# A change to a kernel

A Trainium2 kernel in raw Bass. Each change is traced through the code before it is run; then its result is given, and at the end why.

## The inputs

From the reference program:

~~~python
D_MODEL = 1024
BATCH = 1
SEQ = 256
DEPTH = 2
HEAD_DIM = D_MODEL // 8
DILATED_CONFIGS = ((128, 1), (512, 4), (2048, 16))
N_GROUPS = len(DILATED_CONFIGS)
N_SLOT_HEADS = 4
N_ATTN_HEADS = N_GROUPS * N_SLOT_HEADS
QKV_WIDTH = 3 * N_ATTN_HEADS * HEAD_DIM
ATTN_WIDTH = N_SLOT_HEADS * HEAD_DIM
N_MEM = 256
N_MEM_HEADS = 4
MEM_WIDTH = N_MEM_HEADS * HEAD_DIM
N_FOURIER_GROUPS = 4
FOURIER_GROUP_DIM = HEAD_DIM
FOURIER_WIDTH = N_FOURIER_GROUPS * FOURIER_GROUP_DIM
MIX_WIDTH = ATTN_WIDTH + MEM_WIDTH
D_FF = ((8 * D_MODEL // 3 + 255) // 256) * 256
N_EXPERTS = 8
TOP_K = 2
D_FF_EXPERT = 7 * D_MODEL // 2
ALPHA = (2.0 * DEPTH) ** 0.25
BETA = (8.0 * DEPTH) ** -0.25
LN_EPS = 1e-5
NEG_INF = -1e30
N_EVEN = (DEPTH + 1) // 2
N_ODD = DEPTH // 2
kernel_name = "hybrid_dilated_fourier_memory_moe_encoder"
~~~

The reference program's inputs, by name, type and shape:

~~~text
x: float32 [1, 256, 1024]
mem: float32 [1, 256, 1024]
a_w_in: float32 [1, 1024, 5120]
a_w_mem_kv: float32 [1, 1024, 1024]
a_w_out: float32 [1, 1024, 1024]
a_ln1_g: float32 [1, 1024]
a_ln1_b: float32 [1, 1024]
a_ffn_gate: float32 [1, 1024, 2816]
a_ffn_up: float32 [1, 1024, 2816]
a_ffn_down: float32 [1, 2816, 1024]
a_ln2_g: float32 [1, 1024]
a_ln2_b: float32 [1, 1024]
b_w_in: float32 [1, 1024, 1024]
b_fourier_g: float32 [1, 4, 128]
b_w_mem_kv: float32 [1, 1024, 1024]
b_w_out: float32 [1, 1024, 1024]
b_ln1_g: float32 [1, 1024]
b_ln1_b: float32 [1, 1024]
b_router_w: float32 [1, 1024, 8]
b_router_b: float32 [1, 8]
b_moe_gate: float32 [1, 8, 1024, 3584]
b_moe_up: float32 [1, 8, 1024, 3584]
b_moe_down: float32 [1, 8, 3584, 1024]
b_ln2_g: float32 [1, 1024]
b_ln2_b: float32 [1, 1024]
~~~

## The kernel

This version passes the check below. Parts that the changes do not touch are left out, as marked.

~~~python
import concourse.bass as bass
from concourse import mybir
from contextlib import ExitStack
def hybrid_encoder(nc, t):
    f32, f32r, i32 = mybir.dt.float32, mybir.dt.float32r, mybir.dt.int32
    ALU, ACT, AX = mybir.AluOpType, mybir.ActivationFunctionType, mybir.AxisListType
    P = 128
    _, S, D = t["x"].shape
    TT = S // P
    KC = D // P
    NM = t["mem"].shape[1]
    HD = D // 8
    NS = 4
    NG = 3
    AW = NS * HD
    FF = t["a_ffn_gate"].shape[2]
    NE, FE = t["b_moe_gate"].shape[1], t["b_moe_gate"].shape[3]
    PW = 512
    UNIT = 2048
    SCALE = float(HD) ** -0.5
# ... lines 21 to 23 left out
    NH = NG * NS
    assert (P, TT, KC, NM, AW) == (128, 2, 8, S, PW)
    PANEL = KC * PW // UNIT
    PROJ = t["a_w_in"].shape[2] // PW
    U_MEM_A = 0
    U_MEM_B = U_MEM_A + 2 * PANEL
    U_IN_A = U_MEM_B + 2 * PANEL
    U_OUT_A = U_IN_A + PROJ * PANEL
    U_FFN = U_OUT_A + 2 * PANEL
# ... lines 33 to 35 left out
    U_FFN_DOWN = U_FFN + FULL * 2 * PANEL + 2
    FCH = FF // P
    U_IN_B = U_FFN_DOWN + FCH // 2
    U_OUT_B = U_IN_B + 2 * PANEL
    U_MOE = U_OUT_B + 2 * PANEL
# ... lines 41 to 44 left out
    R = 6
    RD = 3
    CAP = P
    ctx = ExitStack()
    with ctx:
        base = (nc.sbuf_base + 31) // 32 * 32
        SLOT = UNIT * 4
        def at(name, shape, dt, off):
            return nc.alloc_sbuf_tensor_at(name, shape, dt, offset=base + off)
        RAW = at("RAW", [P, R, UNIT], f32, 0)
        HI = at("HI", [P, R, UNIT], f32r, R * SLOT)
        EXT = (R + RD) * SLOT
        EXT2 = EXT + RD * SLOT
        LOD = at("LOD", [P, RD, UNIT], f32r, EXT2)
        LOE = at("LOE", [P, RD, UNIT], f32r, EXT2 + RD * SLOT)
        REST0 = EXT2 + 2 * RD * SLOT
        EXTB = EXT2 + RD * SLOT
        QKT = at("QKT", [P, 2 * NH, S], f32, EXT)
# ... lines 63 to 79 stand in the diff
        MIXH = at("MIXH", [P, KC, S], f32r, REST0 + 8192)
        MIXL = at("MIXL", [P, KC, S], f32r, REST0 + 16384)
        M0 = REST0 + 24576
# ... lines 83 to 89 stand in the diff
        HB = at("HB", [P, TT, PW], f32, M0 + 12288)
        M1 = M0 + 16384
        QMT = at("QMT", [P, NS, S], f32, M1)
        KMT = [at("KMT0", [P, NS, S], f32, M1 + 4096), at("KMT1", [P, NS, S], f32, M1 + 8192)]
        VM = [at("VM0", [P, TT, PW], f32, M1 + 12288), at("VM1", [P, TT, PW], f32, M1 + 16384)]
        C0 = M1 + 20480
        IDN = at("IDN", [P, P], f32, C0)
        SM = at("SM", [P, 320], f32, C0 + 512)
        XG = at("XG", [P, TT, D], f32, REST0 + 8192)
        XEH = at("XEH", [P, KC, CAP], f32r, M0)
        XEL = at("XEL", [P, KC, CAP], f32r, M0 + 4096)
        ESIG = at("ESIG", [P, PW], f32, M0 + 8192)
        EH = at("EH", [P, PW], f32, M0 + 10240)
        EHTH = at("EHTH", [P, PW // P, CAP], f32r, M0 + 12288)
        EHTL = at("EHTL", [P, PW // P, CAP], f32r, M0 + 14336)
        YH = at("YH", [P, D], f32r, M1)
        YL = at("YL", [P, D], f32r, M1 + 4096)
        CURS = at("CURS", [P, TT, CAP], f32r, M1 + 8192)
# ... lines 108 to 111 left out
        RTL = at("RTL", [P, KC, S], f32r, M0 + 8192)
        RW = at("RW", [P, KC, NE], f32, M1)
        RWP = at("RWP", [P, KC, P], f32r, M1 + 4096)
        LT = at("LT", [2 * NE, S], f32, M1 + 8192)
# ... lines 116 to 125 left out
        CG = at("CG", [P, 1], f32, M1 + 12064)
        LNG4 = at("LNG4", [P, D], f32, M1 + 12288)
        LNB4 = at("LNB4", [P, D], f32, M1 + 16384)
        MX, NMX, SUM, RSUM = SM[:, 0:2], SM[:, 2:4], SM[:, 4:6], SM[:, 6:8]
        MXB, NMXB, SUMB, RSUMB = SM[:, 8:10], SM[:, 10:12], SM[:, 12:14], SM[:, 14:16]
# ... lines 131 to 133 left out
        FBN = SM[:, 72:120].rearrange("p (g s) -> p g s", g=8)
        FMV = SM[:, 120:136].rearrange("p (g s) -> p g s", g=8)
        FVE, FRS = SM[:, 136:144], SM[:, 144:152]
        PS = ctx.enter_context(nc.psum_tensor("PS", [P, 8, PW], f32))
# ... lines 138 to 142 left out
        used = sem("used")
        x_in, mem_in, idn_in, mask_in = sem("x_in"), sem("mem_in"), sem("idn_in"), sem("mask_in")
        ln_in, b_in, r_in, ln4_in, out_done = sem("ln_in"), sem("b_in"), sem("r_in"), sem("ln4_in"), sem("out_done")
        tp_done = sem("tp_done")
        th_done = sem("th_done")
        tp_free = sem("tp_free")
        pan_free = sem("pan_free")
        sc_done, sc_free, mx_done, ex_done = sem("sc_done"), sem("sc_free"), sem("mx_done"), sem("ex_done")
        pn_done, ptp_done, pt_done = sem("pn_done"), sem("ptp_done"), sem("pt_done")
        o_done, oh_done, ol_done = sem("o_done"), sem("oh_done"), sem("ol_done")
# ... lines 153 to 155 left out
        fa_done, fac_done = sem("fa_done"), sem("fac_done")
        xs_done, rw_done, lg_done = sem("xs_done"), sem("rw_done"), sem("lg_done")
# ... lines 158 to 165 left out
        fyh_done, fyl_done, fscat_done = sem("fyh_done"), sem("fyl_done"), sem("fscat_done")
        shift_done = sem("shift_done")
        v_chain = sem("v_chain")
        block = ctx.enter_context(nc.Block())
        def rows(w, k0, k1, c0, cn):
# ... lines 171 to 184 stand in the diff
            dense_units.append(rows(w[0], 0, KC, FULL * PW, REST))
        for n in range(FCH // 2):
# ... lines 187 to 194 stand in the diff
                w = t["b_moe_down"][0, e, bass.ds(p * PW + h * 2 * P, 2 * P), :]
                return w.rearrange("(c p) n -> p c n", p=P)
            w = t["b_moe_gate" if kind == "gate" else "b_moe_up"]
            return w[0, e, 4 * h * P:(4 * h + 4) * P, bass.ds(p * PW, PW)].rearrange("(c p) n -> p c n", p=P)
# ... lines 199 to 206 left out
        F_MEM, F_X = 0, 4
        F_K = 8
# ... lines 209 to 216 left out
        def fill_view(f, dst):
            c, w = dst.shape[1], dst.shape[2]
            return fbank(f)[:, 0:c * w].rearrange("p (c w) -> p c w", w=w)
        KPAN = {0: (0, KMT[0]), 2: (1, KMT[1])}
        for n in range(6):
# ... lines 222 to 240 stand in the diff
                sp.dma_start(RAW[:, u % R].rearrange("p (c n) -> p c n", c=c), src).then_inc(raw_in[u % R], 16)
            def load(ub, kind, e, p, h, o):
                sp.wait_ge(lo_done, ub + (o - R + 1))
                s, _turn = slot_of(o)
                c = 2 if kind == "down" else 4
                sp.dma_start(RAW[:, s].rearrange("p (c n) -> p c n", c=c),
                             expert_unit(kind, e, p, h)).then_inc(raw_in[s], 16)
# ... lines 248 to 261 left out
            sp.wait_ge(route_done, 1)
            n_pass = sp.value_load(NP_[0:1, 0:1], min_val=1, max_val=2)
            with sp.If(n_pass > 1):
                with sp.Fori(0, NE) as e:
# ... lines 266 to 277 stand in the diff
            for k, (g, b, s, n) in enumerate(norms):
                gp.wait_ge(s, n)
                gp.dma_start(LNG[:, :], t[g][0].partition_broadcast(P)).then_inc(ln_in, 16)
                gp.dma_start(LNB[:, :], t[b][0].partition_broadcast(P)).then_inc(ln_in, 16)
                if k == 1:
                    gp.wait_ge(x_done, 4)
                    gp.dma_start(DFTP[:, :, :], t["c_dftp"]).then_inc(b_in, 16)
                    gp.dma_start(DFTC[:, :, :], t["c_dftc"]).then_inc(b_in, 16)
# ... lines 286 to 295 left out
        def _(act):
            def hi(u):
                act.wait_ge(raw_in[u % R], 16 * (u // R + 1))
                if u >= RD:
                    act.wait_ge(used, u - RD + 1)
                nc.scalar.activation(HI[:, u % RD], RAW[:, u % R], ACT.Copy).then_inc(hi_done, 1)
            def hi_fill(f, dst):
                act.wait_ge(tp_done, f + 1)
                nc.scalar.activation(dst, fill_view(f, dst), ACT.Copy).then_inc(th_done, 1)
            def hi_fills(f0, dst):
                for j in range(2 * TT):
                    tt, k = divmod(j, 2)
                    hi_fill(f0 + j, dst[:, 4 * k:4 * k + 4, tt * P:(tt + 1) * P])
            def panel_out(n, dst, lo_bank):
                u = 2 * n if n < PAN_B else U_IN_B + 2 * (n - PAN_B)
                act.wait_ge(used, u + PANEL)
# ... lines 312 to 343 stand in the diff
            def hi_first(o):
                s, turn = slot_of(o)
                act.wait_ge(raw_in[s], turn * 16)
                nc.scalar.activation(HI[:, split_slot(o)], RAW[:, s], ACT.Copy).then_inc(hi_done, 1)
# ... lines 348 to 365 stand in the diff
            def sigmoids(p, w):
                act.wait_ge(used, U_FFN + 4 * p + (2 if p < FULL else 1))
                if p > 0:
                    act.wait_ge(h_done, p)
# ... lines 370 to 385 left out
            hi(U_FFN_DOWN + 2)
            hi(U_FFN_DOWN + 3)
            hidden_hi(FULL, 2)
            for u in range(U_FFN_DOWN + 4, U_IN_B + RD):
# ... lines 390 to 415 stand in the diff
            act.wait_ge(used, U_MOE)
            hi_first(RD)
            deviations(2)
            hi_first(RD + 1)
            hi_fills(F_X3, RTH)
            hi_first(RD + 2)
            act.wait_ge(x_done, 6)
            nc.scalar.activation(X[:, :, :], XG[:, :, :], ACT.Copy, scale=ALPHA).then_inc(xs_done, 1)
            act.wait_ge(le_done, 1)
            nc.scalar.activation(RS[:, 3], RS[:, 3], ACT.Exp).then_inc(ex8_done, 1)
# ... lines 426 to 435 left out
            def y_hi(done):
                for half in range(2):
                    nc.scalar.activation(YH[:, half * PW:(half + 1) * PW], PS[:, 2 + half], ACT.Copy,
                                         scale=CG[:, 0:1]).then_inc(done, 1)
# ... lines 440 to 494 left out
        def _(dve):
            chain = [0]
            def link(ins):
                mark(ins)
                settle()
            def mark(ins):
                chain[0] += 1
                ins.then_inc(v_chain, 1)
            def settle(n=None):
                dve.wait_ge(v_chain, chain[0] if n is None else n)
            def lo(u):
                dve.wait_ge(hi_done, u + 1)
                nc.vector.tensor_tensor(LOD[:, u % RD], RAW[:, u % R], HI[:, u % RD].bitcast(f32),
                                        ALU.subtract).then_inc(lo_done, 1)
            def lo_fills(f0, hi_t, lo_t, k0=0, c=4, n=2 * TT):
                for j in range(n):
                    tt, k = divmod(j, 2) if n == 2 * TT else (j, k0)
                    f = f0 + j
                    s0 = next(b for b in sorted(TH, reverse=True) if b <= f)
                    sl = (slice(None), slice(4 * k, 4 * k + c), slice(tt * P, (tt + 1) * P))
                    dve.wait_ge(th_done, TH[s0] + f - s0 + 1)
                    nc.vector.tensor_tensor(lo_t[sl], fill_view(f, lo_t[sl]), hi_t[sl].bitcast(f32),
                                            ALU.subtract).then_inc(tp_free, 1)
            def transposed_panel(f0, dst):
                for b in range(2):
# ... lines 520 to 579 stand in the diff
                dve.wait_ge(used, units)
                for tt in range(TT):
                    x = X[:, tt, half * PW:(half + 1) * PW]
                    mark(nc.vector.scalar_tensor_tensor(out=x, in0=x, scalar=ALPHA, in1=PS[:, half_bank(half, tt)],
                                                        op0=ALU.mult, op1=ALU.add))
                for tt in range(TT):
                    settle(chain[0] - TT + 1)
                    stats(tt, half)
            def norm(k, gain, bias, dst):
# ... lines 589 to 594 left out
                for tt in range(TT):
                    mark(nc.vector.scalar_tensor_tensor(out=X[:, tt, :], in0=X[:, tt, :], scalar=MV[:, tt, 0:1],
                                                        in1=gain[:, :], op0=ALU.subtract, op1=ALU.mult))
                    if tt == 0:
                        dve.wait_ge(sd_done, k + 1)
                        link(nc.vector.reciprocal(RSTD, RSTD))
                for tt in range(TT):
                    settle()
                    nc.vector.scalar_tensor_tensor(out=dst[:, tt, :], in0=X[:, tt, :], scalar=RSTD[:, tt:tt + 1],
                                                   in1=bias[:, :], op0=ALU.mult, op1=ALU.add).then_inc(x_done, 1)
# ... lines 605 to 624 stand in the diff
            lo_fills(F_X1, XTH, XTL)
            def gated(p, w):
                dve.wait_ge(sig_done, TT * (p + 1))
                nc.vector.tensor_tensor(SIG[:, :, 0:w], PS[:, 0:2, 0:w], SIG[:, :, 0:w], ALU.mult).then_inc(gs_done, 1)
            def hidden(p, w):
                dve.wait_ge(used, U_FFN + 4 * p + (4 if p < FULL else 2))
# ... lines 631 to 633 left out
                nc.vector.tensor_tensor(HB[:, :, 0:w], PS[:, 2:4, 0:w], SIG[:, :, 0:w], ALU.mult).then_inc(h_done, 1)
# ... lines 635 to 653 left out
            for u in range(U_FFN_DOWN + 4, U_IN_B + 2):
                lo(u)
            for half in range(2):
                residual(half, U_IN_B)
# ... lines 658 to 693 stand in the diff
            link(nc.vector.memset(POSC[:, :, 0, :], -1.0))
            nc.vector.memset(POSC[:, :, 1, :], 0.0).then_inc(acc_done, 4)
            dve.wait_ge(acc_done, 4)
            lo_first(RD)
            logit, rank, sel, ex, top = (RS[:, i] for i in (0, 1, 2, 3, 4))
            dve.wait_ge(lg_done, 1)
            nc.vector.tensor_copy(LT[:, :], PS[0:2 * NE, 0, 0:S]).then_inc(lt_done, 1)
# ... lines 701 to 843 left out
        def _(pe):
# ... lines 845 to 848 left out
            def fills(f0, src, n=2 * TT):
                for j in range(n):
                    tt, k = divmod(j, 2)
                    fill(f0 + j, [src[:, tt, (4 * k + i) * P:(4 * k + i + 1) * P] for i in range(4)])
# ... lines 853 to 861 left out
            def unit(u, xh, xl, k0, c, banks, first, last):
                w = UNIT // c
                n = w // len(banks)
                wh = HI[:, u % RD].rearrange("p (c n) -> p c n", c=c)
                wl = LOD[:, u % RD].rearrange("p (c n) -> p c n", c=c)
                pe.wait_ge(lo_done, u + 1)
                for i in range(c):
                    for half in range(len(banks)):
                        for tt in range(TT):
                            tok, col = slice(tt * P, (tt + 1) * P), slice(half * n, (half + 1) * n)
                            ins = three(PS[:, banks[half] + tt, 0:n], xh[:, k0 + i, tok], xl[:, k0 + i, tok],
                                        wh[:, i, col], wl[:, i, col], first and i == 0, last and i == c - 1)
                ins.then_inc(used, 1)
            def first_panel(u, f0, src, n_norm, bank, xh=XTH, xl=XTL):
# ... lines 876 to 882 left out
                for tt in range(TT):
                    pe.wait_ge(tp_free, f0 + 2 * tt + 2)
                    tok = slice(tt * P, (tt + 1) * P)
                    for c in range(KC):
                        h, i = divmod(c, 4)
                        wh = HI[:, (u + h) % RD].rearrange("p (c n) -> p c n", c=4)[:, i, :]
                        wl = LOD[:, (u + h) % RD].rearrange("p (c n) -> p c n", c=4)[:, i, :]
                        ins = three(PS[:, bank + tt], xh[:, c, tok], xl[:, c, tok], wh, wl, c == 0, c == KC - 1)
                        if tt == TT - 1 and i == 3:
                            ins.then_inc(used, 1)
# ... lines 893 to 951 stand in the diff
                    pe.wait_ge(pan_free, n - 1)
# ... lines 953 to 969 stand in the diff
                    fill(F_H + 2 * p + tt, [HB[:, tt, i * P:(i + 1) * P] for i in range(c)])
            for p in range(FULL):
                if p > 0:
                    pe.wait_ge(gs_done, p)
# ... lines 974 to 994 left out
            for g in range(NS):
                if g == 2:
                    pe.wait_ge(pan_free, PAN_B + 2)
                for tt in range(TT):
                    last = nc.tensor.matmul(PS[:, g], UF[:, tt, g * HD:(g + 1) * HD], DFTP[:, tt, :],
                                            start=(tt == 0), stop=(tt == TT - 1))
                last.then_inc(fa_done, 1)
# ... lines 1002 to 1020 stand in the diff
            for c in range(KC):
                nc.tensor.matmul(PS[:, 0, 0:S], RWP[:, c, :], RTH[:, c, :], start=(c == 0), stop=False)
                last = nc.tensor.matmul(PS[:, 0, 0:S], RWP[:, c, :], RTL[:, c, :], start=False, stop=(c == KC - 1))
            last.then_inc(lg_done, 1)
            pe.wait_ge(lt_done, 1)
            for tt in range(TT):
                last = nc.tensor.transpose(PS[:, 1, tt * 2 * NE:(tt + 1) * 2 * NE], LT[:, tt * P:(tt + 1) * P],
                                           IDN[0:2 * NE, 0:2 * NE])
            last.then_inc(ltt_done, 1)
# ... lines 1030 to 1039 left out
            def gather(cur):
                pe.wait_ge(cur_done, cur)
                for c in range(KC):
                    for tt in range(TT):
                        last = nc.tensor.matmul(PS[:, 5 + c // 4, (c % 4) * P:(c % 4 + 1) * P],
# ... lines 1045 to 1048 left out
            def scatter(done):
                for i in range(4):
                    tt, half = divmod(i, 2)
# ... lines 1052 to 1137 left out
            pe.wait_ge(fyl_done, 2)
            scatter(fscat_done)
def _constants(shapes):
    import numpy as np
    s, p = shapes["x"][1], 128
# ... lines 1143 to 1155 stand in the diff
    norm = 1.0 / np.sqrt(s * hd)
    dftc = np.stack([np.cos(cang) * norm, -np.sin(cang) * norm], 1).astype(np.float32)
    idx = np.arange(p)
    tri = (idx[:, None] < idx[None, :]).astype(np.float32)
    e = np.arange(8)
# ... lines 1161 to 1185 left out
~~~

## The check

Each version is built for the chip and then run in the instruction-level simulator with its race detector on. The run must end, and the outputs must be finite and agree with the reference within bounds. A version can fail by a data race, a semaphore race, a deadlock, NaN or inf, wrong values, a read of memory that it has not written, or a refusal by the build. The simulator fills memory that was never written with NaN and refuses most reads of bytes that still belong to an earlier tile.

## Change 1, to the kernel above

~~~diff
--- before.py
+++ after.py
@@ -63,17 +63,17 @@
         V = at("V", [P, TT, NG * AW], f32, EXTB)
         TAIL = EXTB + TT * NG * AW * 4
         STG = at("STG", [P, 2, TT, PW], f32, TAIL)
-        PT = at("PT", [P, NG * TT, S], f32, TAIL)
-        MASK = at("MASK", [P, TT, NG, S], f32, TAIL + 6144)
+        PT = at("PT", [P, 8, P], f32, TAIL)
+        MASK = at("MASK", [P, TT, PW], f32, TAIL + 8192)
         HTH = at("HTH", [P, FCH, S], f32r, EXT)
         HTL = at("HTL", [P, FCH, S], f32r, EXTB)
         UF = at("UF", [P, TT, PW], f32, EXT)
         DFTP = at("DFTP", [P, TT, 2 * S], f32, EXT + 4096)
         DFTC = at("DFTC", [P, 2, P], f32, EXT + 8192)
-        FA = at("FA", [P, 2, 2 * S], f32, EXT + 9216)
-        FG = at("FG", [P, AW], f32, EXT + 13312)
-        STGB = at("STGB", [P, TT, PW], f32, EXTB)
-        PTB = at("PTB", [P, TT, S], f32, EXTB + 4096)
+        FA = at("FA", [P, NS, 2 * S], f32, EXT + 9216)
+        FG = at("FG", [P, AW], f32, EXT + 17408)
+        STGB = at("STGB", [P, TT, PW], f32, EXTB + 2 * SLOT)
+        PTB = at("PTB", [P, 4, P], f32, EXTB + 2 * SLOT + 4096)
         X = at("X", [P, TT, D], f32, REST0)
         XTH = at("XTH", [P, KC, S], f32r, REST0 + 8192)
         XTL = at("XTL", [P, KC, S], f32r, REST0 + 16384)
@@ -83,7 +83,7 @@
         MEMX = at("MEMX", [P, TT, D], f32, RD * 0 + EXT)
         MTH = at("MTH", [P, KC, S], f32r, M0)
         MTL = at("MTL", [P, KC, S], f32r, M0 + 8192)
-        PR = at("PR", [P, 2, TT, NG * S], f32, M0)
+        PR = at("PR", [P, 2, TT, PW], f32, M0)
         LNG = at("LNG", [P, D], f32, M0)
         LNB = at("LNB", [P, D], f32, M0 + 4096)
         SIG = at("SIG", [P, TT, PW], f32, M0 + 8192)
@@ -171,14 +171,15 @@
             return w[k0 * P:k1 * P, bass.ds(c0, cn)].rearrange("(c p) n -> p c n", p=P)
         def panel_units(w, c0):
             return [rows(w, 4 * h, 4 * h + 4, c0, PW) for h in range(PANEL)]
+        def out_units(w):
+            return [rows(w, 4 * h, 4 * h + 4, n * PW, PW) for h in range(2) for n in range(2)]
         dense_units = []
         for w in (t["a_w_mem_kv"], t["b_w_mem_kv"]):
             for n in range(2):
                 dense_units += panel_units(w[0], n * PW)
         for n in range(PROJ):
             dense_units += panel_units(t["a_w_in"][0], n * PW)
-        for n in range(2):
-            dense_units += panel_units(t["a_w_out"][0], n * PW)
+        dense_units += out_units(t["a_w_out"][0])
         for n in range(FULL):
             dense_units += panel_units(t["a_ffn_gate"][0], n * PW) + panel_units(t["a_ffn_up"][0], n * PW)
         for w in (t["a_ffn_gate"], t["a_ffn_up"]):
@@ -187,8 +188,7 @@
             dense_units.append(rows(t["a_ffn_down"][0], 2 * n, 2 * n + 2, 0, D))
         for n in range(2):
             dense_units += panel_units(t["b_w_in"][0], n * PW)
-        for n in range(2):
-            dense_units += panel_units(t["b_w_out"][0], n * PW)
+        dense_units += out_units(t["b_w_out"][0])
         assert len(dense_units) == U_MOE
         def expert_unit(kind, e, p, h):
             if kind == "down":
@@ -222,19 +222,48 @@
             KPAN[4 + n] = (2 + n, QKT[:, NS * n:NS * n + NS])
         KPAN[13] = (8, QMT)
         PAN_OUT_A, PAN_B, PAN_OUT_B = 14, 14, 16
-        JOBS = [("slot", h, h, NG) for h in range(NS)] + [("mem0", h, NS + h, 1) for h in range(NS)]
-        JOBS += [("mem1", h, NS + h, 1) for h in range(NS)]
+        JOBS = [("slot", h, h) for h in range(NS)] + [("mem0", h, NS + h) for h in range(NS)]
+        JOBS += [("mem1", h, NS + h) for h in range(NS)]
+        JOBS_A, JOBS_B = range(0, 2 * NS), range(2 * NS, 3 * NS)
+        def width(j):
+            return PW if JOBS[j][0] == "slot" else S
+        def blocks(j):
+            out = [(tt, kt * P) for kt in range(TT) for tt in range(TT)]
+            if JOBS[j][0] == "slot":
+                out += [(tt, grp * P) for grp in (2, 3) for tt in range(TT)]
+            return out
+        def score_bank(j, tt):
+            if j in JOBS_A:
+                return PS[:, 2 * (j % 2) + tt, 0:width(j)]
+            return PS[:, 4 + j % 2, tt * S:(tt + 1) * S]
+        def scores_of(j):
+            if j in JOBS_A:
+                return PS[:, 2 * (j % 2):2 * (j % 2) + 2, 0:width(j)]
+            return PS[:, 4 + j % 2].rearrange("p (t s) -> p t s", t=TT)
+        def prob_blocks(j):
+            if j in JOBS_A:
+                return PS[:, 4:6].rearrange("p b n -> p (b n)")[:, 0:len(blocks(j)) * P]
+            return PS[:, 6]
+        def prob_sbuf(j):
+            return (PT if j in JOBS_A else PTB)[:, 0:len(blocks(j)), :].rearrange("p b n -> p (b n)")
         O_FOURIER = 2 * NS
         def o_index(j):
             return j if j < O_FOURIER else j + NS
+        def out_bank(i):
+            if i < O_FOURIER:
+                return PS[:, 6 + i % 2, 0:S]
+            if i < O_FOURIER + NS:
+                return PS[:, i - O_FOURIER, 0:S]
+            return PS[:, 7, 0:S]
         def half_bank(half, tt):
             return half * 2 + tt
         @block.sync
         def _(sp):
             sp.dma_start(IDN[:, :], t["c_ident"]).then_inc(idn_in, 16)
-            sp.dma_start(MEMX[:, :, :], t["mem"][0].rearrange("(t p) d -> p t d", p=P)).then_inc(mem_in, 16)
-            sp.dma_start(X[:, :, :], t["x"][0].rearrange("(t p) d -> p t d", p=P)).then_inc(x_in, 16)
+            sp.dma_start(MEMX[:, :, :], t["mem"][0].rearrange("(p t) d -> p t d", t=TT)).then_inc(mem_in, 16)
             for u, src in enumerate(dense_units):
+                if u == 2:
+                    sp.dma_start(X[:, :, :], t["x"][0].rearrange("(p t) d -> p t d", t=TT)).then_inc(x_in, 16)
                 if u >= R:
                     sp.wait_ge(lo_done, u - R + 1)
                 c = src.shape[1]
@@ -266,12 +295,12 @@
                     expert(1, e)
             for tt in range(TT):
                 sp.wait_ge(x_done, 6 + tt + 1)
-                sp.dma_start(t["out"][0, tt * P:(tt + 1) * P, :], X[:, tt, :]).then_inc(out_done, 16)
+                sp.dma_start(t["out"][0].rearrange("(p t) d -> p t d", t=TT)[:, tt, :], X[:, tt, :]).then_inc(out_done, 16)
             sp.wait_ge(out_done, 16 * TT)
         @block.gpsimd
         def _(gp):
-            gp.wait_ge(tp_free, F_K + 2 * 8)
-            gp.dma_start(MASK[:, :, :, :], t["c_mask"]).then_inc(mask_in, 16)
+            gp.wait_ge(used, 4)
+            gp.dma_start(MASK[:, :, :], t["c_mask"]).then_inc(mask_in, 16)
             norms = [("a_ln1_g", "a_ln1_b", ol_done, 2 * NS),
                      ("a_ln2_g", "a_ln2_b", x_done, 2),
                      ("b_ln1_g", "b_ln1_b", ol_done, 4 * NS)]
@@ -312,32 +341,23 @@
                 if n in KPAN and KPAN[n][0] >= 2:
                     act.wait_ge(tp_done, F_K + 2 * (KPAN[n][0] - 1))
                 nc.scalar.activation(dst, PS[:, lo_bank:lo_bank + 2], ACT.Copy).then_inc(pan_free, 1)
-            def attention(jobs):
-                def exps(j):
-                    act.wait_ge(mx_done, j + 1)
-                    b, w = j % 2, JOBS[j][3] * S
-                    nmx, total = (NMX, SUM) if b == 0 else (NMXB, SUMB)
-                    for tt in range(TT):
-                        nc.scalar.activation(PR[:, b, tt, 0:w], PR[:, b, tt, 0:w], ACT.Exp, bias=nmx[:, tt:tt + 1],
-                                             scale=SCALE, accum_out=total[:, tt:tt + 1]).then_inc(ex_done, 1)
-                def probs_t(j):
-                    act.wait_ge(ptp_done, j + 1)
-                    if j > 0:
-                        act.wait_ge(o_done, o_index(j - 1) + 1)
-                    g = JOBS[j][3]
-                    dst = PTB if j >= O_FOURIER else PT
-                    nc.scalar.activation(dst[:, 0:g * TT, :].rearrange("p a s -> p (a s)"),
-                                         PS[:, 3:6].rearrange("p b n -> p (b n)")[:, 0:g * TT * S],
-                                         ACT.Copy).then_inc(pt_done, 1)
-                exps(jobs[0])
-                for j in jobs:
-                    probs_t(j)
-                    if j + 1 in jobs:
-                        exps(j + 1)
-                    mix_hi(o_index(j), JOBS[j][2])
+            def exps(j):
+                act.wait_ge(mx_done, j + 1)
+                b, w = j % 2, width(j)
+                nmx, total = (NMX, SUM) if b == 0 else (NMXB, SUMB)
+                for tt in range(TT):
+                    nc.scalar.activation(PR[:, b, tt, 0:w], PR[:, b, tt, 0:w], ACT.Exp, bias=nmx[:, tt:tt + 1],
+                                         scale=SCALE, accum_out=total[:, tt:tt + 1]).then_inc(ex_done, 1)
+            def probs_t(j):
+                act.wait_ge(ptp_done, j + 1)
+                if j > 0:
+                    act.wait_ge(o_done, o_index(j - 1) + 1)
+                nc.scalar.activation(prob_sbuf(j), prob_blocks(j), ACT.Copy).then_inc(pt_done, 1)
+            def job_hi(j):
+                mix_hi(o_index(j), JOBS[j][2])
             def mix_hi(i, chunk):
                 act.wait_ge(o_done, i + 1)
-                nc.scalar.activation(MIXH[:, chunk, :], PS[:, 6 + i % 2, 0:S], ACT.Copy).then_inc(oh_done, 1)
+                nc.scalar.activation(MIXH[:, chunk, :], out_bank(i), ACT.Copy).then_inc(oh_done, 1)
             def deviations(k):
                 act.wait_ge(var_done, k + 1)
                 nc.scalar.activation(RSTD, VE, ACT.Sqrt).then_inc(sd_done, 1)
@@ -348,18 +368,27 @@
             hi_fills(F_MEM, MTH)
             for u in range(RD):
                 hi(u)
-            hi_fills(F_X, XTH)
             for n in range(PAN_B):
                 hi(2 * n + 3)
                 hi(2 * n + 4)
+                if n == 0:
+                    hi_fills(F_X, XTH)
                 if n in KPAN:
                     panel_out(n, STG[:, KPAN[n][0] % 2], 2 * (n % 2))
                 elif n in (1, 3):
                     panel_out(n, VM[n // 2][:, :, :], 2 * (n % 2))
                 else:
                     panel_out(n, V[:, :, (n - 10) * PW:(n - 9) * PW], 2 * (n % 2))
-            attention(range(0, 2 * NS))
-            for u in range(U_OUT_A + RD, U_FFN + RD):
+            exps(0)
+            exps(1)
+            for j in JOBS_A:
+                probs_t(j)
+                job_hi(j)
+                if j + 2 in JOBS_A:
+                    exps(j + 2)
+                if j == JOBS_A[-2]:
+                    hi(U_OUT_A + RD)
+            for u in range(U_OUT_A + RD + 1, U_FFN + RD):
                 hi(u)
             deviations(0)
             hi_fills(F_X1, XTH)
@@ -390,26 +419,32 @@
                 hi(u)
             deviations(1)
             hi_fills(F_X2, XTH)
-            for u in (U_IN_B + 3, U_IN_B + 4):
-                hi(u)
+            hi(U_IN_B + 3)
             panel_out(PAN_B, UF[:, :, :], 0)
-            hi(U_IN_B + 5)
+            hi(U_IN_B + 4)
             act.wait_ge(fvar_done, 1)
             nc.scalar.activation(FRS, FVE, ACT.Sqrt).then_inc(fsd_done, 1)
+            hi(U_IN_B + 5)
             hi(U_IN_B + 6)
             panel_out(PAN_B + 1, STGB[:, :, :], 2)
             for g in range(NS):
                 act.wait_ge(fa_done, g + 1)
-                if g >= 2:
-                    act.wait_ge(o_done, O_FOURIER + g - 1)
-                nc.scalar.activation(FA[:, g % 2], PS[:, g], ACT.Copy).then_inc(fac_done, 1)
-                if g >= 1:
-                    mix_hi(O_FOURIER + g - 1, g - 1)
-            mix_hi(O_FOURIER + NS - 1, NS - 1)
-            attention(range(2 * NS, 3 * NS))
-            hi(U_MOE - 1)
-            for o in range(RD):
-                hi_first(o)
+                nc.scalar.activation(FA[:, g], PS[:, g], ACT.Copy).then_inc(fac_done, 1)
+            b0 = JOBS_B[0]
+            exps(b0)
+            for g in range(NS):
+                mix_hi(O_FOURIER + g, g)
+            exps(b0 + 1)
+            for j in JOBS_B:
+                probs_t(j)
+                job_hi(j)
+                if j + 2 in JOBS_B:
+                    exps(j + 2)
+                if j == b0:
+                    hi(U_MOE - 1)
+                elif j in (b0 + 1, b0 + 2):
+                    hi_first(j - b0 - 1)
+            hi_first(RD - 1)
             act.wait_ge(r_in, 80)
             act.wait_ge(rw_done, 1)
             nc.scalar.activation(RWP[:, :, 0:NE], RW[:, :, :], ACT.Copy).then_inc(rw_done, 1)
@@ -520,60 +555,43 @@
                     dve.wait_ge(tp_done, f0 + b + 1)
                     d = dst[:, 2 * b:2 * b + 2, :]
                     nc.vector.tensor_copy(d, fill_view(f0 + b, d)).then_inc(tp_free, 1)
-            def attention(jobs):
-                def scores(j):
-                    kind, h, _, g = JOBS[j]
-                    b = j % 2
-                    flat = PS[:, 0:3].rearrange("p b n -> p (b n)")
-                    dve.wait_ge(sc_done, j + 1)
-                    if j >= 2:
-                        dve.wait_ge(ptp_done, j - 1)
-                    if kind == "slot":
-                        if j == 0:
-                            dve.wait_ge(mask_in, 16)
-                        for i in range(NG):
-                            slope = 2.0 ** (-(i * NS + h + 1) * 8.0 / NH)
-                            ins = nc.vector.scalar_tensor_tensor(
-                                out=PR[:, b, :, i * S:(i + 1) * S], in0=MASK[:, :, i, :], scalar=slope / SCALE,
-                                in1=flat.rearrange("p (t g s) -> p t g s", t=TT, g=NG)[:, :, i, :],
-                                op0=ALU.mult, op1=ALU.add)
-                            link(ins) if i < NG - 1 else ins.then_inc(sc_free, 1)
-                    else:
-                        nc.vector.tensor_copy(PR[:, b, :, 0:S], flat[:, 0:TT * S].rearrange("p (t s) -> p t s", t=TT)
-                                              ).then_inc(sc_free, 1)
-                def maxima(j):
-                    b, w = j % 2, JOBS[j][3] * S
-                    mx, nmx = (MX, NMX) if b == 0 else (MXB, NMXB)
-                    dve.wait_ge(sc_free, j + 1)
-                    link(nc.vector.tensor_reduce(mx, PR[:, b, :, 0:w], AX.X, ALU.max))
-                    nc.vector.tensor_scalar(nmx, mx, -SCALE, None, ALU.mult).then_inc(mx_done, 1)
-                def normalise(j):
-                    b, w = j % 2, JOBS[j][3] * S
-                    total, r = (SUM, RSUM) if b == 0 else (SUMB, RSUMB)
-                    dve.wait_ge(ex_done, TT * (j + 1))
-                    link(nc.vector.reciprocal(r, total))
-                    for tt in range(TT):
-                        nc.vector.tensor_scalar(PR[:, b, tt, 0:w], PR[:, b, tt, 0:w], r[:, tt:tt + 1], None,
-                                                ALU.mult).then_inc(pn_done, 1)
-                scores(jobs[0])
-                maxima(jobs[0])
-                for j in jobs:
-                    if j + 1 in jobs:
-                        scores(j + 1)
-                    normalise(j)
-                    if j + 1 in jobs:
-                        maxima(j + 1)
-                    if j - 1 in jobs:
-                        mix_lo(o_index(j - 1), JOBS[j - 1][2])
-                mix_lo(o_index(jobs[-1]), JOBS[jobs[-1]][2])
+            def scores(j):
+                kind, h, _ = JOBS[j]
+                dst = PR[:, j % 2, :, 0:width(j)]
+                dve.wait_ge(sc_done, j + 1)
+                if j >= 2:
+                    dve.wait_ge(ptp_done, j - 1)
+                if kind == "slot":
+                    if j == 0:
+                        dve.wait_ge(mask_in, 16)
+                    nc.vector.scalar_tensor_tensor(out=dst, in0=MASK[:, :, :], in1=scores_of(j),
+                                                   scalar=2.0 ** (-(h + 1) * 8.0 / NH) / SCALE,
+                                                   op0=ALU.mult, op1=ALU.add).then_inc(sc_free, 1)
+                else:
+                    nc.vector.tensor_copy(dst, scores_of(j)).then_inc(sc_free, 1)
+            def maxima(j):
+                mx, nmx = (MX, NMX) if j % 2 == 0 else (MXB, NMXB)
+                dve.wait_ge(sc_free, j + 1)
+                link(nc.vector.tensor_reduce(mx, PR[:, j % 2, :, 0:width(j)], AX.X, ALU.max))
+                nc.vector.tensor_scalar(nmx, mx, -SCALE, None, ALU.mult).then_inc(mx_done, 1)
+            def normalise(j):
+                b, w = j % 2, width(j)
+                total, r = (SUM, RSUM) if b == 0 else (SUMB, RSUMB)
+                dve.wait_ge(ex_done, TT * (j + 1))
+                link(nc.vector.reciprocal(r, total))
+                for tt in range(TT):
+                    nc.vector.tensor_scalar(PR[:, b, tt, 0:w], PR[:, b, tt, 0:w], r[:, tt:tt + 1], None,
+                                            ALU.mult).then_inc(pn_done, 1)
+            def job_lo(j):
+                mix_lo(o_index(j), JOBS[j][2])
+            def mix_lo(i, chunk):
+                dve.wait_ge(oh_done, i + 1)
+                nc.vector.tensor_tensor(MIXL[:, chunk, :], out_bank(i), MIXH[:, chunk, :].bitcast(f32),
+                                        ALU.subtract).then_inc(ol_done, 1)
             def lo_first(o):
                 dve.wait_ge(hi_done, U_MOE + o + 1)
                 nc.vector.tensor_tensor(lo_slot(split_slot(o)), RAW[:, slot_of(o)[0]], HI[:, split_slot(o)].bitcast(f32),
                                         ALU.subtract).then_inc(lo_done, 1)
-            def mix_lo(i, chunk):
-                dve.wait_ge(oh_done, i + 1)
-                nc.vector.tensor_tensor(MIXL[:, chunk, :], PS[:, 6 + i % 2, 0:S], MIXH[:, chunk, :].bitcast(f32),
-                                        ALU.subtract).then_inc(ol_done, 1)
             def stats(tt, half):
                 mark(nc.vector.bn_stats(BN[:, tt, 6 * half:6 * half + 6], X[:, tt, half * PW:(half + 1) * PW]))
             def residual(half, units):
@@ -605,20 +623,30 @@
             lo_fills(F_MEM, MTH, MTL)
             for u in range(RD):
                 lo(u)
-            lo_fills(F_X, XTH, XTL)
             for n in range(PAN_B):
-                if n > 0 and n - 1 in KPAN:
-                    lo(2 * n + 3)
-                    lo(2 * n + 4)
+                lo(2 * n + 3)
+                lo(2 * n + 4)
+                if n == 0:
+                    lo_fills(F_X, XTH, XTL)
+                elif n - 1 in KPAN:
                     transposed_panel(F_K + 2 * KPAN[n - 1][0], KPAN[n - 1][1])
-                else:
-                    lo(2 * n + 3)
-                    lo(2 * n + 4)
+            scores(0)
+            maxima(0)
             transposed_panel(F_K + 2 * KPAN[PAN_B - 1][0], KPAN[PAN_B - 1][1])
-            attention(range(0, 2 * NS))
-            lo(U_OUT_A + 3)
+            scores(1)
+            normalise(0)
+            maxima(1)
+            for j in JOBS_A:
+                if j + 1 in JOBS_A:
+                    normalise(j + 1)
+                if j + 2 in JOBS_A:
+                    scores(j + 2)
+                    maxima(j + 2)
+                if j == JOBS_A[-1]:
+                    lo(U_OUT_A + RD)
+                job_lo(j)
             lo(U_OUT_A + 4)
-            residual(0, U_OUT_A + 2)
+            residual(0, U_OUT_A + 3)
             lo(U_OUT_A + 5)
             residual(1, U_OUT_A + 4)
             norm(0, LNG, LNB, X)
@@ -658,36 +686,53 @@
             norm(1, LNG, LNB, X)
             lo_fills(F_X2, XTH, XTL)
             lo(U_IN_B + 2)
+            nc.vector.memset(RWP[:, :, :].bitcast(f32), 0.0).then_inc(rw_done, 1)
             lo(U_IN_B + 3)
-            lo(U_IN_B + 4)
             uv = UF[:, :, :].rearrange("p t (g c) -> p (t g) c", c=HD)
             dve.wait_ge(pan_free, PAN_B + 1)
             for i in range(TT * NS):
-                link(nc.vector.bn_stats(FBN[:, i, :], uv[:, i, :]))
-                link(nc.vector.bn_aggr(FMV[:, i, :], FBN[:, i, :]))
+                mark(nc.vector.bn_stats(FBN[:, i, :], uv[:, i, :]))
+            settle()
+            for i in range(TT * NS):
+                mark(nc.vector.bn_aggr(FMV[:, i, :], FBN[:, i, :]))
+            settle()
             nc.vector.tensor_scalar(FVE, FMV[:, :, 1], EPS, None, ALU.add).then_inc(fvar_done, 1)
-            lo(U_IN_B + 5)
             dve.wait_ge(fsd_done, 1)
             link(nc.vector.reciprocal(FRS, FRS))
             for i in range(TT * NS):
-                link(nc.vector.tensor_scalar(uv[:, i, :], uv[:, i, :], FMV[:, i, 0:1], FRS[:, i:i + 1],
+                mark(nc.vector.tensor_scalar(uv[:, i, :], uv[:, i, :], FMV[:, i, 0:1], FRS[:, i:i + 1],
                                              ALU.subtract, ALU.mult))
             dve.wait_ge(b_in, 48)
+            settle()
             for tt in range(TT):
                 nc.vector.tensor_tensor(UF[:, tt, :], UF[:, tt, :], FG[:, :], ALU.mult).then_inc(un_done, 1)
-            lo(U_IN_B + 6)
+            for u in range(U_IN_B + 4, U_OUT_B + RD):
+                lo(u)
             transposed_panel(F_QB, QMT)
+            b0 = JOBS_B[0]
+            scores(b0)
+            maxima(b0)
+            scores(b0 + 1)
+            normalise(b0)
+            maxima(b0 + 1)
             for g in range(NS):
                 mix_lo(O_FOURIER + g, g)
-            attention(range(2 * NS, 3 * NS))
-            lo(U_MOE - 1)
-            residual(0, U_OUT_B + 2)
-            for o in range(RD):
-                lo_first(o)
-            nc.vector.memset(RWP[:, :, :].bitcast(f32), 0.0).then_inc(rw_done, 1)
+            for j in JOBS_B:
+                if j + 1 in JOBS_B:
+                    normalise(j + 1)
+                if j + 2 in JOBS_B:
+                    scores(j + 2)
+                    maxima(j + 2)
+                if j == b0 + 1:
+                    lo(U_MOE - 1)
+                elif j > b0 + 1:
+                    lo_first(j - b0 - 2)
+                job_lo(j)
+            lo_first(RD - 1)
             dve.wait_ge(rw_done, 2)
             nc.vector.tensor_tensor(RWP[:, :, NE:2 * NE], RW[:, :, :], RWP[:, :, 0:NE].bitcast(f32),
                                     ALU.subtract).then_inc(rw_done, 1)
+            residual(0, U_OUT_B + 3)
             residual(1, U_OUT_B + 4)
             norm(2, LNG, LNB, XG)
             lo_fills(F_X3, RTH, RTL)
@@ -893,59 +938,55 @@
             def panel(u, xh, xl, bank):
                 unit(u, xh, xl, 0, 4, (bank,), True, False)
                 unit(u + 1, xh, xl, 4, 4, (bank,), False, True)
-            def attention(jobs, vals):
-                flat = PS[:, 0:3].rearrange("p b n -> p (b n)")
-                flat_t = PS[:, 3:6].rearrange("p b n -> p (b n)")
-                def scores(j):
-                    kind, h, _, g = JOBS[j]
-                    if j > 0:
-                        pe.wait_ge(sc_free, j)
-                    for tt in range(TT):
-                        for i in range(g):
-                            if kind == "slot":
-                                q, k = QKT[:, i * NS + h, :], QKT[:, NH + i * NS + h, :]
-                            else:
-                                q, k = QMT[:, h, :], KMT[0 if kind == "mem0" else 1][:, h, :]
-                            o = (tt * g + i) * S
-                            last = nc.tensor.matmul(flat[:, o:o + S], q[:, tt * P:(tt + 1) * P], k, start=True, stop=True)
-                    last.then_inc(sc_done, 1)
-                def probs_t(j):
-                    g = JOBS[j][3]
-                    pe.wait_ge(pn_done, TT * (j + 1))
-                    if j > 0:
-                        pe.wait_ge(pt_done, j)
-                    for a in range(g * TT):
+            def scores(j):
+                kind, h, _ = JOBS[j]
+                if j >= 2:
+                    pe.wait_ge(sc_free, j - 1)
+                for tt in range(TT):
+                    out, tok = score_bank(j, tt), slice(tt * P, (tt + 1) * P)
+                    if kind == "slot":
+                        nc.tensor.matmul(out[:, 0:S], QKT[:, h, tok], QKT[:, NH + h, :], start=True, stop=True)
+                        for grp in (1, 2):
+                            last = nc.tensor.matmul(out[:, (grp + 1) * P:(grp + 2) * P], QKT[:, grp * NS + h, tok],
+                                                    QKT[:, NH + grp * NS + h, tok], start=True, stop=True)
+                    else:
+                        last = nc.tensor.matmul(out, QMT[:, h, tok], KMT[0 if kind == "mem0" else 1][:, h, :],
+                                                start=True, stop=True)
+                last.then_inc(sc_done, 1)
+            def probs_t(j):
+                pe.wait_ge(pn_done, TT * (j + 1))
+                if j > 0:
+                    pe.wait_ge(pt_done, j)
+                for b, (tt, col) in enumerate(blocks(j)):
+                    last = nc.tensor.transpose(prob_blocks(j)[:, b * P:(b + 1) * P], PR[:, j % 2, tt, col:col + P],
+                                               IDN[:, :])
+                last.then_inc(ptp_done, 1)
+            def values(j):
+                kind, h, _ = JOBS[j]
+                i = o_index(j)
+                pe.wait_ge(pt_done, j + 1)
+                if j in JOBS_A and j >= 2:
+                    pe.wait_ge(ol_done, i - 1)
+                elif j in JOBS_B and j > JOBS_B[0]:
+                    pe.wait_ge(ol_done, i)
+                out, probs, cols = out_bank(i), prob_sbuf(j), slice(h * HD, (h + 1) * HD)
+                for kt in range(TT):
+                    v = V[:, kt, cols] if kind == "slot" else VM[0 if kind == "mem0" else 1][:, kt, cols]
+                    last = nc.tensor.matmul(out, v, probs[:, kt * S:(kt + 1) * S], start=(kt == 0),
+                                            stop=(kind != "slot" and kt == TT - 1))
+                if kind == "slot":
+                    for grp in (1, 2):
                         for tt in range(TT):
-                            last = nc.tensor.transpose(flat_t[:, a * S + tt * P:a * S + (tt + 1) * P],
-                                                       PR[:, j % 2, tt, a * P:(a + 1) * P], IDN[:, :])
-                    last.then_inc(ptp_done, 1)
-                def values(j):
-                    kind, h, _, g = JOBS[j]
-                    i = o_index(j)
-                    pe.wait_ge(pt_done, j + 1)
-                    if i >= 2:
-                        pe.wait_ge(ol_done, i - 1)
-                    src = PTB if j >= O_FOURIER else PT
-                    for a in range(g * TT):
-                        grp, kt = divmod(a, TT)
-                        last = nc.tensor.matmul(PS[:, 6 + i % 2, 0:S], vals(kind, kt, grp, h), src[:, a, :],
-                                                start=(a == 0), stop=(a == g * TT - 1))
-                    last.then_inc(o_done, 1)
-                scores(jobs[0])
-                for j in jobs:
-                    if j + 1 in jobs:
-                        scores(j + 1)
-                    probs_t(j)
-                    values(j)
-            def values_of(kind, kt, grp, h):
-                if kind == "slot":
-                    return V[:, kt, grp * AW + h * HD:grp * AW + (h + 1) * HD]
-                return VM[0 if kind == "mem0" else 1][:, kt, h * HD:(h + 1) * HD]
+                            b = 2 * (grp + 1) + tt
+                            v = V[:, tt, grp * AW + h * HD:grp * AW + (h + 1) * HD]
+                            last = nc.tensor.matmul(out[:, tt * P:(tt + 1) * P], v, probs[:, b * P:(b + 1) * P],
+                                                    start=False, stop=(grp == 2 and tt == TT - 1))
+                last.then_inc(o_done, 1)
+            def out_unit(u0, k):
+                unit(u0 + k, MIXH, MIXL, 4 * (k // 2), 4, (2 * (k % 2),), k < 2, k >= 2)
             pe.wait_ge(idn_in, 16)
             pe.wait_ge(mem_in, 16)
             fills(F_MEM, MEMX)
-            pe.wait_ge(x_in, 16)
-            fills(F_X, X)
             pe.wait_ge(tp_free, F_MEM + 4)
             for n in range(PAN_B):
                 if n >= 2:
@@ -953,17 +994,34 @@
                 if n == 4:
                     pe.wait_ge(tp_free, F_X + 4)
                 panel(2 * n, MTH if n < 4 else XTH, MTL if n < 4 else XTL, 2 * (n % 2))
+                if n == 0:
+                    pe.wait_ge(x_in, 16)
+                    fills(F_X, X)
                 if n - 1 in KPAN:
                     k = KPAN[n - 1][0]
                     pe.wait_ge(pan_free, n)
                     panel_fills(F_K + 2 * k, STG[:, k % 2])
+            pe.wait_ge(tp_free, F_K + 2 * 8)
+            pe.wait_ge(pan_free, PAN_B - 1)
+            scores(0)
             pe.wait_ge(pan_free, PAN_B)
+            scores(1)
             panel_fills(F_K + 2 * KPAN[PAN_B - 1][0], STG[:, KPAN[PAN_B - 1][0] % 2])
             pe.wait_ge(tp_free, F_K + 2 * 9)
-            attention(range(0, 2 * NS), values_of)
+            for j in JOBS_A:
+                if j == JOBS_A[-1]:
+                    pe.wait_ge(ol_done, NS)
+                    pe.wait_ge(sc_free, 2 * NS)
+                    out_unit(U_OUT_A, 0)
+                probs_t(j)
+                if j == JOBS_A[-1]:
+                    out_unit(U_OUT_A, 1)
+                if j + 2 in JOBS_A:
+                    scores(j + 2)
+                values(j)
             pe.wait_ge(ol_done, 2 * NS)
-            for half in range(2):
-                panel(U_OUT_A + 2 * half, MIXH, MIXL, half_bank(half, 0))
+            out_unit(U_OUT_A, 2)
+            out_unit(U_OUT_A, 3)
             def hidden_fills(p, c):
                 pe.wait_ge(h_done, p + 1)
                 for tt in range(TT):
@@ -1002,19 +1060,28 @@
             pe.wait_ge(pan_free, PAN_B + 2)
             panel_fills(F_QB, STGB)
             pe.wait_ge(tp_free, F_QB + 2)
+            b0 = JOBS_B[0]
+            scores(b0)
+            scores(b0 + 1)
             for g in range(NS):
-                i = O_FOURIER + g
                 pe.wait_ge(fac_done, g + 1)
-                if g >= 2:
-                    pe.wait_ge(ol_done, i - 1)
                 for half in range(2):
-                    last = nc.tensor.matmul(PS[:, 6 + i % 2, 0:S], DFTC[:, half, :], FA[:, g % 2, half * S:(half + 1) * S],
-                                            start=(half == 0), stop=(half == 1))
+                    last = nc.tensor.matmul(out_bank(O_FOURIER + g), DFTC[:, half, :],
+                                            FA[:, g, half * S:(half + 1) * S], start=(half == 0), stop=(half == 1))
                 last.then_inc(o_done, 1)
-            attention(range(2 * NS, 3 * NS), values_of)
+            for j in JOBS_B:
+                if j == b0 + 1:
+                    pe.wait_ge(ol_done, O_FOURIER + NS)
+                    out_unit(U_OUT_B, 0)
+                elif j == b0 + 3:
+                    out_unit(U_OUT_B, 1)
+                probs_t(j)
+                if j + 2 in JOBS_B:
+                    scores(j + 2)
+                values(j)
             pe.wait_ge(ol_done, 4 * NS)
-            for half in range(2):
-                panel(U_OUT_B + 2 * half, MIXH, MIXL, half_bank(half, 0))
+            out_unit(U_OUT_B, 2)
+            out_unit(U_OUT_B, 3)
             first_panel(None, F_X3, XG, 2, None)
             pe.wait_ge(rw_done, 3)
             pe.wait_ge(tp_free, F_X3 + 4)
@@ -1143,13 +1210,17 @@
     hd, tiles = shapes["x"][2] // 8, shapes["x"][1] // 128
     pos = np.arange(s)
     gap = np.abs(pos[:, None] - pos[None, :])
-    mask = np.full((p, tiles, 3, s), -1e30, np.float32)
+    order = pos.reshape(p, tiles).T
+    mask = np.full((p, tiles, 4 * p), -1e30, np.float32)
     for g, (window, dilation) in enumerate(((128, 1), (512, 4), (2048, 16))):
         seen = (gap % dilation == 0) & (gap <= window // 2)
-        m = np.where(seen, -gap, -1e30).astype(np.float32)
+        m = np.where(seen, -gap * 2.0 ** (-8.0 * g / 3), -1e30)
         for tt in range(tiles):
-            mask[:, tt, g] = m[tt * p:(tt + 1) * p]
+            keys = order.reshape(-1) if g == 0 else order[tt]
+            first = 0 if g == 0 else (g + 1) * p
+            mask[:, tt, first:first + len(keys)] = m[np.ix_(order[tt], keys)]
     ang = 2 * np.pi * (np.outer(pos, pos) % s) / s
+    ang = ang[np.ix_(order.reshape(-1), order.reshape(-1))]
     both = np.concatenate([np.cos(ang), np.sin(ang)], 1).astype(np.float32)
     ch = np.arange(hd)
     cang = 2 * np.pi * (np.outer(ch, ch) % hd) / hd
~~~

### Trace

1. The hunks, in order.
 - Buffers: `PT` becomes [P,8,P] at TAIL, `MASK` [P,TT,PW] at TAIL+8192, `FA` four-deep. `FG`, `STGB` and `PTB` move; `PR` is 512 wide.
 - `out_units`: output-projection units run k-half outer, column half inner.
 - Helpers: `score_bank`, `prob_blocks`, `out_bank`, and others.
 - Loads and stores use token order "(p t)". The X load comes after unit 1. The MASK load waits `used` 4.
 - ACT, DVE and PE attention is re-pipelined, with output units and first expert splits interleaved.
 - The Fourier norm uses batched marks. The `RWP` memset moves earlier.
 - Constants: packed mask, permuted DFT.

2. Bytes. SLOT = 8192, EXT = 73728, EXT2 = 98304, EXTB = 122880, REST0 = 147456. V takes 12288, so TAIL..REST0 is 12288.
 - STG takes TAIL..+8192 and PT takes 4096 inside it. MASK is 2*512*4 = 4096 at +8192 and ends exactly at REST0. It no longer touches STG, so dropping the wait for `tp_free` 24 is harmless. MEMX (EXT..+8192) does not reach it.
 - FA is 8192 at EXT+9216, ending at 17408. FG ends at 19456, below 24576.
 - STGB ends at EXTB+20480 and PTB at +22528, below 24576.
 - PR is 8192 at M0.

3. PT shares bytes with STG[:,0], which panel 13 (k=8) uses. Can ACT write PT too early? ACT `probs_t(0)` waits `ptp_done` 1. PE issues those transposes after `wait_ge(tp_free, F_K + 2 * 9)`, so the STG reads are over.

4. Token order. Tile tt, partition p holds token 2p+tt, and `order = pos.reshape(p, tiles).T` says the same. Dilations 4 and 16 need even gaps, so groups 1 and 2 see only keys of the same tile. Dropping cross-tile blocks loses only zeros.
 - Slope of group i is 2^(-(4i+h+1)*8/12) = 2^(-(h+1)*8/12) * 2^(-8i/3). The mask carries the second factor and the scalar the first.
 - Memory keys and values are permuted together. `ang` is permuted on both axes. The store uses the same view. MoE ranks only choose slots.

5. Score layout. Columns 0:256 are group 0, 256:384 group 1, 384:512 group 2. PE writes `(grp + 1) * P`, the mask `first = (g + 1) * p`, and blocks use cols 256 and 384. Transposed blocks: b = 2*kt+tt for group 0, then 4+tt and 6+tt, matching `b = 2 * (grp + 1) + tt`. V's key tile is tt. All agree.

6. Accumulation in `values`. The kt=0 matmul has start over all 256 columns, and the later ones have start=False on halves already set. Could the missing stop on columns 0:128 matter? The Trainium skill's PSUM page says `last_mm` acts like flag 0, so the sum holds. Score matmuls with several starts in one bank do not accumulate; a start clears bits, not data.

7. Early fills. PE runs units 0 and 1, then `fills(F_X, X)`. ACT `hi(3)` and `hi(4)` need `used` 1 and 2, which come from panel 0. DVE does lo(3), lo(4), then `lo_fills(F_X)`. Fill counts still run 0–3, 4–7, then F_K. No cycle. `fbank` is left out; `fill_view` still uses it with unchanged indices.

8. Start of attention A.
 - Panel 12 used banks 0,1, and `scores(0)` waits `pan_free` 13. Panel 13 used banks 2,3, and `scores(1)` waits 14. QKT is complete at `tp_free` 24.
 - DVE takes `scores(0)` and `maxima(0)` before the k=8 transpose copies. PE issues `scores(0)` without needing those.
 - DVE `scores(1)` follows the copies, and PE `scores(1)` precedes the fills. No cycle.

9. Job loop A, middle trip j=3. PE `probs_t(3)` waits `pn_done` 8 and `pt_done` 3. `scores(5)` waits `sc_free` 4, so job 3 has left banks 2,3. `values(3)` waits `ol_done` 2, so job 1 has left bank 7. DVE `scores(5)` waits `ptp_done` 4, so PR[:,1] is free. ACT waits `o_done` 3 before rewriting PT.

10. Last trips of A. At j=7 PE waits `ol_done` 4 and `sc_free` 8, and writes banks 0,1.
 - DVE `scores(7)` runs in trip 5 and needs only `sc_done` 8 and `ptp_done` 6, both earlier on PE.
 - ACT `hi(31)` in trip 6 waits `used` 29, given by out_unit 0. That unit needs lo(28), already done. DVE lo(31) is in trip 7, after `normalise(7)`. PE's `probs_t(7)` can proceed.
 - `residual(0, U_OUT_A + 3)` reads banks 0,1 once k=0 and k=2 are done, while k=3 writes banks 2,3. k = 2h+n matches `out_units`, chunk 4h and bank 2n.

11. Unit counts. The main loop ends at hi(30) = U_OUT_A+2, then 31, then `range(U_OUT_A + RD + 1, ...)`. DVE: 31, 32, 33. In B: hi +3, +4, +5, +6, with lo +2, +3, then +4..+6, then U_MOE-1. Each unit occurs once, in order.
 - hi(U_IN_B+5) needs `used` U_IN_B+3, from panel 15's first unit, whose lo(+2) precedes the Fourier work.

12. Fourier statistics. `mark` eight, `settle`, `mark` eight, `settle`; each group has its own bytes. FRS is linked before use, and the second `settle` stands before the FG multiply. The Trainium skill's Vector page says the DRAIN does not make such same-engine reads safe and names a semaphore as one cure, and these waits supply it.

13. B banks. DFT stage one is in banks 0–3. Stage two writes bank g after `fac_done` g+1. Scores are in 4,5, probabilities in 6, job outputs in 7.
 - PE waits `tp_free` F_QB+2 before scores. Out_unit 0 waits `ol_done` 12, so all Fourier outputs are read. `values(9)` waits `ol_done` 13, freeing bank 7.
 - FA has four slots, so no reuse wait is needed.

14. B cycle check.
 - DVE: scores 8, scores 9, `normalise(8)`, `maxima(9)`, the Fourier lows. ACT: exps(8), Fourier highs, exps(9). PE issues scores 8 and 9 and the DFT before `probs_t(8)`.
 - In trip 8 ACT hi(U_MOE-1) waits `used` U_OUT_B+1, given at PE trip 9's start, which needs `ol_done` 12 and lo(U_OUT_B), already done.
 - DVE lo(U_MOE-1) in trip 9 follows `maxima(11)`. `lo_first(0)` in trip 10 needs ACT's trip 9, and `lo_first(1)` in trip 11 needs trip 10. No cycle.

15. Early expert splits. `split_slot` is left out. HI slots 3, 4, 5 are EXT, EXT+8192, EXT+16384, and LOE mirrors them at EXTB.
 - If o maps to 3+o, `hi_first(0)` covers UF and DFTP, already read before `fa_done` 4. `hi_first(1)` covers DFTC and part of FA, read before `o_done` 12. `hi_first(2)` covers the rest of FA, and FG.
 - `lo_first(0)` and `lo_first(1)` hit EXTB..+16384, now free. `lo_first(2)` hits STGB and PTB after the last `job_lo`.

16. RWP memset covers M1+4096..8192, which is KMT0. Its last reads are jobs 4–7, whose `sc_done` DVE waited on. B reads KMT1 and QMT, which do not overlap. `rw_done` stays 1 (DVE), 2 (ACT), 3 (DVE). The RW load is left out and unaltered.

17. LNG/LNB over PR: loads wait `ol_done` 8 and 16, after every transpose of PR. `SUM`, `NMX`: `maxima(j+2)` follows `normalise(j)`, which waited `ex_done`. Closed.

18. Weighing. No step leaves a fault. The riskiest new access is `lo_first(2)` over PTB and STGB; `job_lo(j)` ahead of it, through `oh_done` and `o_done`, closes it. The remaining doubt lies in left-out slot and fill helpers. The forecast is a pass.

Verdict before the run: it passes the check (chance of passing: 84 in 100).

### Result

The version passed the check.

## Why change 1 passed

A near version failed with a data race:

~~~text
PsumBankConflict: PSUM bank conflict (core 0): PE WRITE(PS) and the earlier DVE READ(PS) both use PSUM bank 7, partitions 0-31, and nothing orders them: the earlier instruction is DVE instruction #269 and engine PE is only synchronized with DVE instructions through #268.
Prior Instruction I-2018 : DVE TensorTensor wait:S[oh_done]>=13 out=[dt.float32r@MIXL_71_set+1024:[[2048, 128], [1, 256]]] in=[dt.float32@PS_set+3584:[[4096, 128], [1, 256]], dt.float32@MIXH_70_set+1024:[[2048, 128], [1, 256]]] op=AluOpType.subtract  update:S[ol_done]++1
[cut]
~~~

From that version to this one:

~~~diff
--- before.py
+++ after.py
@@ -255,5 +255,5 @@
             if i < O_FOURIER + NS:
                 return PS[:, i - O_FOURIER, 0:S]
-            return PS[:, 7, (i % 2) * S:(i % 2 + 1) * S]
+            return PS[:, 7, 0:S]
         def half_bank(half, tt):
             return half * 2 + tt
@@ -966,6 +966,8 @@
                 i = o_index(j)
                 pe.wait_ge(pt_done, j + 1)
-                if i >= 2:
+                if j in JOBS_A and j >= 2:
                     pe.wait_ge(ol_done, i - 1)
+                elif j in JOBS_B and j > JOBS_B[0]:
+                    pe.wait_ge(ol_done, i)
                 out, probs, cols = out_bank(i), prob_sbuf(j), slice(h * HD, (h + 1) * HD)
                 for kt in range(TT):
~~~

Bank 7 is where it could most easily have broken: all four jobs of `JOBS_B` put their outputs there. PE `values(9)` has i = 13 and starts that bank again after `job_lo(8)` has read it as i = 12. The line that keeps this right is `pe.wait_ge(ol_done, i)`. It waits for 13, the count that `mix_lo(12, 4)` raises.

The near version alternated halves of the bank, `(i % 2) * S:(i % 2 + 1) * S`, and waited only for `ol_done` i - 1 = 12. The last Fourier `mix_lo` already meets that count. Its message shows the DVE read: `oh_done` >= 13, MIXL offset 1024 = chunk 4, PS offset 3584 = bank 7. That is `job_lo(8)`, DVE #269, while PE was ordered only through #268. The PE instruction is not printed; likely it is a matmul of `values(9)`.

The deciding rule comes from the message and from the Trainium skill's PSUM page: engines must be kept apart by bank and 32-partition quadrant, so disjoint columns of one bank still collide. Attention A can keep the i - 1 wait because `6 + i % 2` alternates whole banks.

On a chip. No chip run of this version is shown, and a pass in the simulator leaves that open.

The trace in hindsight. The forecast was right. Step 13 decided it: "`values(9)` waits `ol_done` 13, freeing bank 7" is the reuse that the near version left unordered. Step 18 ranked `lo_first(2)` as the riskiest access instead; its closure by `job_lo` stands.

Step 12 is false in "the second `settle` stands before the FG multiply". The printed code has three: the first after `bn_stats`, the second after `bn_aggr`, and the third, after the `b_in` wait, is the one before that multiply. The ordering conclusion survives.

Step 15 rested on the left-out `split_slot`, step 7 on the left-out `fbank`, and step 16 left the unseen RW load open. The pass settles these doubts for the simulator run only.

To carry over. When outputs that alternated between two PSUM banks are moved into one bank, recount the reuse wait: the previous output's last read must be ordered before the next write, even if the columns are disjoint.
